# A change to a kernel

A Trainium2 kernel in raw Bass. Each change is traced through the code before it is run; then its result is given, and at the end why.

## The inputs

From the reference program:

~~~python
D_MODEL = 1024
BATCH = 1
SEQ = 512
DEPTH = 2
GRID_W = 64
CTX_LEN = 256
MLA_HEADS = 8
QK_NOPE = 64
QK_ROPE = 32
V_HEAD = 64
Q_LORA = 384
KV_LORA = 256
AXIS_ROPE = QK_ROPE // 2
ROPE_BASE = 10000.0
Q_BLOCK = 128
FNET_GROUPS = 4
FNET_GROUP_W = 64
FNET_W = FNET_GROUPS * FNET_GROUP_W
HYENA_W = 256
HYENA_CONV = 3
FILTER_EMB = 33
FILTER_ORDER = 64
DECAY_TARGET = 1e-2
FAST_DECAY_PCT = 0.3
SLOW_DECAY_PCT = 1.5
MLA_W = MLA_HEADS * V_HEAD
MIX_W = MLA_W + FNET_W + HYENA_W
OFF_Q = 0
OFF_KV = OFF_Q + Q_LORA
OFF_KR = OFF_KV + KV_LORA
OFF_F = OFF_KR + QK_ROPE
OFF_H = OFF_F + FNET_W
IN_W = OFF_H + 3 * HYENA_W
D_FF = 4 * D_MODEL
N_MOD = 6
EPS = 1e-6
N_MIXERS = 2
N_A_LAYERS = (DEPTH + 1) // 2
N_B_LAYERS = DEPTH // 2
HG_EXPAND = 128
HG_HEADS = D_MODEL // HG_EXPAND
HG_KDIM = HG_EXPAND
HG_VDIM = D_MODEL // HG_HEADS
HG_CHUNK = 32
ATT_HEAD_DIM = 128
ATT_HEADS = D_MODEL // ATT_HEAD_DIM
DILATED_GROUPS = ((128, 1), (512, 4), (2048, 16))
ROPE_THETA = 500000.0
def setup_inputs(seed=0):
    out = dict(first_inputs(seed))
    for name, value in second_inputs(seed + 1).items():
        if name != "x":
            out[name + "_2"] = value
    return out
def setup_inputs(seed=0):
    import zlib
    import numpy as np
    out = dict(_drawn_inputs(seed))
    spreads = {}
    factors = {'ctx': 3.389,
     'norm1_g': 2.864,
     'q_norm_g': 8.0,
     'kv_norm_g': 7.142,
     'hy_conv_b': 8.0,
     'hy_b1': 8.0,
     'hy_freq': 8.0,
     'hy_b2': 8.0}
    for name, (base, spread) in spreads.items():
        noise = np.random.default_rng([zlib.crc32(name.encode()), seed]).standard_normal(out[name].shape)
        drawn = base * np.exp(spread * noise) if base else spread * noise
        out[name] = jnp.asarray(drawn.astype(out[name].dtype))
    for name, factor in factors.items():
        out[name] = (out[name] * factor).astype(out[name].dtype)
    return out
~~~

## The kernel

This version passes the check below. Parts that the changes do not touch are left out, as marked.

~~~python
import itertools
import math
from contextlib import ExitStack, contextmanager
import numpy as np
import concourse.bass as bass
from concourse import mybir
F32 = mybir.dt.float32
F32R = mybir.dt.float32r
I32 = mybir.dt.int32
ALU = mybir.AluOpType
ACT = mybir.ActivationFunctionType
AX = mybir.AxisListType.X
P = 128
# ... lines 14 to 16 left out
T = LX + LC
X_COLS, C_COLS = (0, LX), (LX, T)
DEPTH = 2
EPS = 1e-6
HEADS, NOPE, ROPE, VDIM = 8, 64, 32, 64
QK = NOPE + ROPE
# ... lines 23 to 40 left out
BANKS = 8
# ... lines 42 to 49 left out
        self.sem = nc.alloc_semaphore(name)
        self.step, self.start, self.sent = step, 0, 0
        self.turn = None
# ... lines 53 to 56 left out
    def at(self, n):
        value = (self.start + n) * self.step
        return value if self.turn is None else value + self.turn[0] * (self.turn[1] * self.step)
# ... lines 60 to 69 left out
        def signal(key, name, step=1):
# ... lines 71 to 76 left out
        self.side = [Signal(nc, f"side_weights_landed_{s}", 16) for s in range(2)]
# ... lines 78 to 102 left out
        self.scores = signal("scores", "scores_ready")
        self.masked = signal("masked", "scores_masked")
        self.maxed = signal("maxed", "max_ready")
        self.exped = signal("exped", "exp_ready")
        self.recip = signal("recip", "reciprocal_ready")
        self.probs = signal("probs", "probs_ready")
        self.turned = signal("turned", "probs_transposed")
        self.probs_t = signal("probs_t", "transposed_probs_stored")
        self.mixed = signal("mixed", "values_mixed")
        self.stored = signal("stored", "heads_stored")
# ... lines 113 to 132 left out
        before = list(self.named)
# ... lines 134 to 142 left out
        before = {s: s.start for s in self.all()}
# ... lines 144 to 156 left out
class Split:
    def __init__(self, ctx, nc, name, shape):
        self.hi = ctx.enter_context(nc.sbuf_tensor(name + "_hi", shape, F32R))
# ... lines 160 to 169 left out
        self.w, self.s, self.c0, self.n, self.bias = w, s, c0, n, bias
class Unit:
    def __init__(self, src, kt, n, jobs):
        self.src, self.kt, self.n, self.jobs = src, kt, n, jobs
    def place(self, slot):
        return slot[:, 0:self.kt * self.n].rearrange("p (k n) -> p k n", k=self.kt)
# ... lines 176 to 181 left out
    def __init__(self, w, a, acts, kt, m, n, engine, evac, kind="keep", hidden=None, dst=None, needs=(),
                 after=(), weights_first=True, square=None, where=None, make=None, taken=None, unit=None,
                 ready=None):
        self.where = where
        self.unit, self.ready = unit, ready or {}
        self.make, self.taken = make, taken
        self.w, self.a, self.acts, self.kt, self.m, self.n = w, a, acts, kt, m, n
        self.engine, self.evac, self.kind, self.hidden, self.dst = engine, evac, kind, hidden, dst
        self.needs, self.after, self.weights_first = needs, after, weights_first
        self.square, self.wide, self.sums, self.by_pool, self.slow = square, None, None, False, False
# ... lines 192 to 197 left out
    for at in itertools.chain((BEFORE,), main):
# ... lines 199 to 215 left out
class Region:
    def __init__(self, S, M, slots, banks):
        self.S, self.M, self.slots, self.banks = S, M, slots, banks
        self.jobs, self.units, self.sides, self.taken = [], [], [], {}
        self.landed, self.loaded = [0] * RING, M.loaded
        M.loaded = 0
        self.held, self.slot_turn = {}, -1
        self.group_of = {}
        self.count = {"act": 0, "dve": 0}
# ... lines 225 to 263 left out
        self.banks, self.turn = banks, 0
# ... lines 265 to 278 left out
        S, M = self.S, self.M
# ... lines 280 to 287 left out
    def products(self, pe, j, k0, k1, base, share, cols=None, ready=None):
        S, M = self.S, self.M
# ... lines 290 to 314 left out
    def tensor(self, pe):
        self.split_seen = -1
        for j in self.jobs:
            if j in self.halved:
                jobs, needs = self.halved[j]
# ... lines 320 to 338 left out
    def square_sums(self, act, j):
        S = self.S
        y, _, g, acc, fresh = j.sums
# ... lines 342 to 351 left out
    def add_sums(self, pool, j):
        S = self.S
        y, x, _, acc, fresh = j.sums
        for sig, n in j.sums_after:
# ... lines 356 to 368 left out
        S, M = self.S, self.M
# ... lines 370 to 381 left out
        S, M, unit = self.S, self.M, self.units[u]
# ... lines 383 to 388 left out
        S, M = self.S, self.M
# ... lines 390 to 438 left out
        S, M, unit = self.S, self.M, self.units[u]
# ... lines 440 to 442 left out
    def vector(self, dve):
        S, M = self.S, self.M
# ... lines 445 to 450 left out
        for j in self.jobs:
# ... lines 452 to 463 left out
            if j.square and not j.by_pool:
                _, dst, fresh = j.square
# ... lines 466 to 470 left out
            if j.wide and not j.by_pool:
                _, dst, fresh, _ = j.wide
# ... lines 473 to 481 left out
    def emit(self, nc, ahead=()):
        self.M.loaded = len(ahead)
        with self.S.stage(nc) as block:
            @block.sync
            def _(sp):
# ... lines 487 to 492 left out
            def _(pe):
                weave(self.tensor(pe), [s.tensor(pe) for s in self.sides])
            @block.scalar
            def _(act):
                weave(self.scalar(act), [s.scalar(act) for s in self.sides])
            @block.vector
            def _(dve):
                weave(self.vector(dve), [s.vector(dve) for s in self.sides])
            @block.gpsimd
            def _(pool):
                weave(self.gpsimd(pool), [s.gpsimd(pool) for s in self.sides])
class NormThread(Thread):
    SUM_BANK = 7
    def __init__(self, R, src, a, b, width, scale, bias, split, start, squares, limit, gains=0, lag=1):
        self.S, self.M, self.src, self.a, self.b, self.width = R.S, R.M, src, a, b, width
        self.scale, self.bias, self.split, self.start, self.squares = scale, bias, split, start, squares
# ... lines 509 to 515 left out
    def needs(self):
        return {i * self.kk: [(self.S["norm_lo"], self.batch0 + i + 1)] for i in range(self.n_batches)}
    def at(self, step):
        return self.start + min(self.lag + step, self.limit)
# ... lines 520 to 526 left out
        S, M, n = self.S, self.M, self.first
# ... lines 528 to 534 left out
    def rstd(self, act, bank, summed, logged, ready, n):
        M, a, b = self.M, self.a, self.b
        act.wait_ge(summed.sem, summed.at(n + 1))
        act.activation(M.rs[:, a:b], M.ps[:, bank, 0:b - a], ACT.Ln, scale=1.0 / self.width,
                       bias=M.eps[:, 0:1]).then_inc(*logged.one)
# ... lines 540 to 542 left out
        S = self.S
# ... lines 544 to 547 left out
    def high_parts(self, act, step, pace=0.5):
        S, a, b = self.S, self.a, self.b
        for i in range(self.n_batches):
# ... lines 551 to 556 left out
            for k in range(self.kk):
                f = act.activation(scr[:, k, :], scr[:, k, :], ACT.Identity, scale=self.scale(ks.start + k, a),
                                   bias=self.bias(ks.start + k, a))
# ... lines 560 to 563 left out
        S, a, b = self.S, self.a, self.b
# ... lines 565 to 569 left out
        S = self.S
# ... lines 571 to 574 left out
        S, a, b = self.S, self.a, self.b
# ... lines 576 to 593 left out
class EntryNormThread(NormThread):
# ... lines 595 to 598 left out
    def turn(self):
        return self.at(0) + (0.3 if self.limit == 0 else 0)
    def tensor(self, pe):
        S, M, n, a, b = self.S, self.M, self.first, self.a, self.b
        half = a // (b - a)
        yield self.turn()
        for sig, value in ((S.sq_add, self.squares), (S["wide_add"], self.wides), (S["eps_ones"], 1)):
# ... lines 606 to 616 left out
        S, M, a, b = self.S, self.M, self.a, self.b
# ... lines 618 to 628 left out
        act.activation(rs, rs, ACT.Exp, scale=-0.5).then_inc(*S["norm_rstd"].one)
        act.wait_ge(S["entry_ln"].sem, S["entry_ln"].at(half + 1))
        act.activation(first, first, ACT.Exp, scale=-0.5).then_inc(*S["entry_rstd"].one)
# ... lines 632 to 634 left out
        S, M, a, b = self.S, self.M, self.a, self.b
# ... lines 636 to 653 left out
        self.y, self.last, self.sums = y, last, R.n_sums
# ... lines 655 to 660 left out
        S, M, n, a, b = self.S, self.M, self.post, self.a, self.b
# ... lines 662 to 675 left out
        S, M, n = self.S, self.M, self.post
# ... lines 677 to 686 left out
        act.activation(t, t, ACT.Exp, scale=-0.5).then_inc(*S["post_rstd"].one)
        yield from self.high_parts(act, 2, 1)
    def mean(self, dve):
        S, M, n, a, b = self.S, self.M, self.post, self.a, self.b
# ... lines 691 to 702 left out
        S, M, n, a, b = self.S, self.M, self.post, self.a, self.b
# ... lines 704 to 711 left out
        S = self.S
# ... lines 713 to 715 left out
        S, n = self.S, self.post
# ... lines 717 to 735 left out
class LeaveThread(Thread):
    def __init__(self, R, B, dst, border, half, start):
        self.R, self.S, self.M, self.tok, self.dst, self.border, self.start = R, R.S, R.M, B.tokens, dst, border, start
        self.half = half
        self.items = [(2 * half + t, kh) for t in range(2) for kh in range(2)]
        self.banks = (0, 1, 2, 3) if half else (6,) * 4
# ... lines 742 to 747 left out
        for name, count in (("left_by_dve", (n + 1) // 2), ("left_by_act", n // 2)):
            if count:
                eng.wait_ge(self.S[name].sem, self.S[name].at(count))
    def tensor(self, pe):
        S, M = self.S, self.M
        for i, ((t, kh), bank) in enumerate(zip(self.items, self.banks)):
# ... lines 754 to 760 left out
            for k in range(4):
                tr = pe.transpose(M.ps[:, bank, k * P:(k + 1) * P], M.x[:, 4 * kh + k, t * P:(t + 1) * P], M.ident[:, :])
            tr.then_inc(*S["leave_turned"].one)
    def keep(self, eng, i):
        S, M = self.S, self.M
        t, kh = self.items[i]
        eng.wait_ge(S["leave_turned"].sem, S["leave_turned"].at(self.n0 + i + 1))
        return self.tok[:, t, kh * 512:(kh + 1) * 512], M.ps[:, self.banks[i], :]
    def scalar(self, act):
        for i in (1, 3):
            yield self.start + i // 2
            to, src = self.keep(act, i)
            act.activation(to, src, ACT.Copy).then_inc(*self.S["left_by_act"].one)
# ... lines 774 to 779 left out
        S = self.S
# ... lines 781 to 787 left out
class SplitThread(Thread):
    def __init__(self, R, blocks, split, lo, hi, start, made=()):
        self.made = made
        self.S, self.blocks, self.split, self.lo, self.hi, self.start = R.S, blocks, split, lo, hi, start
# ... lines 792 to 794 left out
    def needs(self):
        return {k: [(self.S["block_lo"], self.first + n + 1)] for n, (k, _) in enumerate(self.blocks)}
    def scalar(self, act):
        yield self.start
        for sig, n in self.made:
            act.wait_ge(sig.sem, sig.at(n))
        for k, block in self.blocks:
            act.activation(self.split.hi[:, k, self.lo:self.hi], block, ACT.Copy).then_inc(*self.S["block_hi"].one)
    def vector(self, dve):
        S = self.S
# ... lines 805 to 809 left out
class SideThread(Thread):
    TURN_BANKS = (6, 5)
    WIDE = 512
    def __init__(self, R, plan, sw, sa, start, pitch, gains, lag=2, free=()):
        self.S, self.M, self.plan, self.sw, self.sa = R.S, R.M, plan, sw, sa
        self.gains, self.lag, self.free = gains, lag, free
        self.times, self.done = [start], [0]
        for side, _ in plan:
# ... lines 818 to 821 left out
    def at(self, u, k):
        at = self.times[u] + (self.times[u + 1] - self.times[u]) * k / KD
        for a, b in self.quiet:
            at += b - a if at > a else 0
        return at
# ... lines 827 to 830 left out
    def sync(self, sp):
        S, n = self.S, 4 * len(self.plan)
        for i in range(n):
# ... lines 834 to 836 left out
            if i == 0:
                for sig, value in self.free:
                    sp.wait_ge(sig.sem, sig.at(value))
# ... lines 840 to 846 left out
    def tensor(self, pe):
        S, M = self.S, self.M
        for u, (side, _) in enumerate(self.plan):
# ... lines 850 to 853 left out
            for c in range(side.n):
                sums = self.column(u, c)
                for b in range(4):
                    part = sums[:, b * P:(b + 1) * P] if len(sums.shape) == 2 else \
                        sums[:, b // 2, b % 2 * P:(b % 2 + 1) * P]
                    tr = pe.transpose(M.ps[:, self.TURN_BANKS[c], b * P:(b + 1) * P], part, M.ident[:, :])
            tr.then_inc(*S.side_turn.one)
    def vector(self, dve):
        S, M = self.S, self.M
        for u, (side, _) in enumerate(self.plan):
# ... lines 864 to 885 left out
        self.side = side
    def vector(self, dve):
        S, M, sides = self.side.S, self.side.M, self.side
        for u, (side, j) in enumerate(sides.plan):
# ... lines 890 to 906 left out
def feature_jobs(acts, kt, blocks, groups, engine, evac, m=P, k0=0, **more):
# ... lines 908 to 915 left out
def norm(nc, S, M, src, kt, width, groups, out, scale, bias=None, split=None, k0=0, add=None, summed=None):
# ... lines 917 to 919 left out
    with S.stage(nc) as block:
        @block.scalar
        def _(act):
# ... lines 923 to 928 left out
            for g, (a, b) in enumerate(groups):
                ln = act.activation(rs[:, a - lo:b - lo], M.ps[:, g, 0:b - a], ACT.Ln, scale=1.0 / width,
                                    bias=M.eps[:, 0:1])
            ln.then_inc(*S.act.one)
            act.wait_ge(S.act.sem, S.act.at(1))
            act.activation(rs[:, 0:w], rs[:, 0:w], ACT.Exp, scale=-0.5).then_inc(*S.rstd.one)
            for k in range(kt if add is None else 0):
# ... lines 936 to 943 left out
                if split:
                    act.wait_ge(S.scaled.sem, S.scaled.at(k + 1))
                    act.activation(split.hi[:, k0 + k, lo:hi], M.f[:, k % 2, 0:w], ACT.Copy).then_inc(*S.hi.one)
        @block.vector
        def _(dve):
# ... lines 949 to 970 left out
        def _(pe):
# ... lines 972 to 982 left out
def chain(eng, sig, ins):
    ins.then_inc(*sig.one)
    eng.wait_ge(sig.sem, sig.at(sig.sent))
def load(nc, S, pairs):
    with S.stage(nc) as block:
        @block.sync
        def _(sp):
# ... lines 990 to 1005 left out
    for _ in range(n):
# ... lines 1007 to 1009 left out
def w_in_units(io, M, h, l):
    def keep(e, acc, b, g):
        m = QK if b == 5 else P
        if b % 2 or l == 0:
            return e.activation(M.p[0:m, b, g[0]:g[1]], acc, ACT.Copy)
        return e.tensor_copy(M.p[0:m, b, g[0]:g[1]], acc)
    out = []
    for c0, blocks in [(512, [4, 5]), (256, [2, 3]), (0, [0, 1]), (OFF_F, [6, 7]), (OFF_H, [8, 9]),
                       (OFF_H + 256, [10, 11]), (OFF_H + 512, [12, 13])]:
        jobs = []
        for g in (C_COLS, X_COLS):
            for n, b in enumerate(blocks):
                if g == X_COLS or l < DEPTH - 1 or b in (3, 4, 5):
                    off, m = (64, QK) if b == 5 else (n * P, P)
                    jobs += feature_jobs(h, KD, [(b, off)], [g], "act" if b % 2 or l == 0 else "dve", keep, m)
        out.append((px_cut(io, l, c0), jobs))
    return out
def braid(threads):
    ahead = [[next(t, None), t] for t in threads]
    while True:
# ... lines 1030 to 1032 left out
        first = min(live, key=lambda a: a[0])
        first[0] = next(first[1], None)
def run_braided(nc, S, threads):
    with S.stage(nc, own=True) as block:
        @block.sync
        def _(sp):
            braid([t.sync(sp) for t in threads])
        @block.tensor
        def _(pe):
            braid([t.tensor(pe) for t in threads])
        @block.scalar
        def _(act):
            braid([t.scalar(act) for t in threads])
        @block.vector
        def _(dve):
            braid([t.vector(dve) for t in threads])
        @block.gpsimd
        def _(pool):
            braid([t.gpsimd(pool) for t in threads])
class BankOwners:
    def __init__(self, M):
        self.M, self.owner = M, {}
    def claim(self, pe, bank, *freed):
        for sig, n in self.owner.pop(bank, ()):
            pe.wait_ge(sig.sem, sig.at(n))
        self.owner[bank] = freed
class MixerBuffers:
    def __init__(self, nc, S, M, io, l, base):
        self.nc, self.S, self.M, self.io, self.l = nc, S, M, io, l
        self.banks = BankOwners(M)
        self.last = l == DEPTH - 1
        self.per_head = 2 if self.last else 3
        def sb(name, shape, kb):
            return nc.alloc_sbuf_tensor_at(f"{name}{l}", shape, F32, offset=base + int(1024 * kb))
        self.wkv = sb("mx_wkv", [P, 2, 2, HEADS * NOPE], 0)
        self.wq = sb("mx_wq", [P, 3, HEADS, P], 8)
        self.q = [sb(f"mx_q{b}_", [P, T], 20 + 6 * b) for b in range(2)]
        self.k = [sb(f"mx_k{b}_", [P, T], 23 + 6 * b) for b in range(2)]
        self.k.append(nc.alloc_sbuf_tensor_at(f"mx_k2_{l}", [P, T], F32, offset=M.slab + THIRD_KEY))
        self.v = sb("mx_v", [P, T // P, HEADS * VDIM], 32)
# ... lines 1073 to 1076 left out
        self.turned = sb("mx_roped", [P, LX], 97.5)
        self.probs = [M.sq[:, :, :].rearrange("p a n -> p (a n)").rearrange("p (k q) -> p k q", k=6),
                      sb("mx_probs", [P, 6, 2 * P], 80)]
        self.m = sb("mx_m", [P, 2, HY], 86)
        self.flat = M.ps[:, :, :].rearrange("p a b -> p (a b)")
# ... lines 1082 to 1090 left out
    def __init__(self, R, M, io, last_reader=None):
        self.S, self.M, self.io, self.last_reader = R.S, M, io, last_reader
        R.sides.append(self)
    def sync(self, sp):
        S, M = self.S, self.M
# ... lines 1096 to 1101 left out
class FourierThread(Thread):
    def __init__(self, X, sb, lo, length, banks, t_in, t_ch, t_tok, before=None):
        self.X, self.lo, self.length, self.nt, self.banks = X, lo, length, length // P, banks
        self.t_in, self.t_ch, self.t_tok, self.before = t_in, t_ch, t_tok, before
# ... lines 1106 to 1109 left out
        wide, short, np_ = self.half + 1, self.half - 1, self.nt // 2
        self.cos = [tok[:, i * wide:(i + 1) * wide] for i in range(np_ + 1)]
        at = (np_ + 1) * wide
# ... lines 1113 to 1118 left out
        X, S = self.X, self.X.S
# ... lines 1120 to 1125 left out
    def tensor(self, pe):
        X, S, M, nt = self.X, self.X.S, self.X.M, self.nt
# ... lines 1128 to 1139 left out
        for f in range(2):
# ... lines 1141 to 1155 left out
            mm.then_inc(*S["fourier_acc"].one)
    def vector(self, dve):
        S, M, n, h = self.X.S, self.X.M, self.length, self.half
        p = M.p[:, 6:8, self.lo:self.lo + n]
        yield self.t_ch - 1
        if self.before:
            dve.wait_ge(S["fourier_acc"].sem, S["fourier_acc"].at(self.f0))
# ... lines 1163 to 1172 left out
        for f in range(2):
            yield self.t_tok[f] + 1
            dve.wait_ge(S["fourier_acc"].sem, S["fourier_acc"].at(self.f0 + f + 1))
# ... lines 1176 to 1181 left out
            dve.tensor_tensor(to[:, n - 1:h:-1], cos, self.folded[:, f, 1:h], ALU.subtract)\
                .then_inc(*S["fourier_out"].one)
class LatentThread(Thread):
    def __init__(self, X, t_kv, t_q):
        self.X, self.t_kv, self.t_q = X, t_kv, t_q
        groups = [X_COLS] if X.last else [X_COLS, C_COLS]
        M = X.M
        self.parts = [(3, 2, KV_LORA, [X_COLS, C_COLS], lambda i: M.f[:, i, :], (4, 5), M.rs[:, :], "kv_norm_g"),
                      (0, 3, Q_LORA, groups, lambda i: X.q_squares[:, i, :], (6, 7), M.sq[:, 0, :], "q_norm_g")]
    def scalar(self, act):
        X, S, M = self.X, self.X.S, self.X.M
        yield 0.1
        for k0, n, _, groups, squares, _, _, _ in self.parts:
            w = groups[-1][1]
            for i in range(n):
                act.activation(squares(i)[:, 0:w], M.p[:, k0 + i, 0:w], ACT.Square).then_inc(*S["latent_sq"].one)
        yield self.t_kv + 0.5
        act.preload_act_table_set("natural_log")
        for part, (_, _, width, groups, _, banks, rs, _) in enumerate(self.parts):
# ... lines 1201 to 1204 left out
        for part, (_, _, _, groups, _, _, rs, _) in enumerate(self.parts):
            w = groups[-1][1]
            act.wait_ge(S["latent_ln"].sem, S["latent_ln"].at(part + 1))
            act.activation(rs[:, 0:w], rs[:, 0:w], ACT.Exp, scale=-0.5).then_inc(*S["latent_rstd"].one)
# ... lines 1209 to 1232 left out
class ValueThread(Thread):
    BANKS = (2, 3, 4, 5)
# ... lines 1235 to 1257 left out
    def scalar(self, act):
        X, S, M = self.X, self.X.S, self.X.M
        for t in range(T // P):
            yield self.start + 1.8 * (t + 1)
            act.wait_ge(S["values_acc"].sem, S["values_acc"].at(t + 1))
            act.activation(X.v[:, t, :], M.ps[:, self.BANKS[t % 4], :], ACT.Copy).then_inc(*S["values_kept"].one)
class KeyRopeThread(Thread):
    BANK = 6
    def __init__(self, X, t_in, start):
        self.X, self.t_in, self.start = X, t_in, start
    def sync(self, sp):
# ... lines 1269 to 1273 left out
        sp.dma_start(X.rope[NOPE:QK, :, :], tables[NOPE:QK]).then_inc(*landed.one)
        sp.dma_start(X.rope[QK:P, 1, :], tables[NOPE:QK, 1]).then_inc(*landed.one)
# ... lines 1276 to 1283 left out
    def vector(self, dve):
# ... lines 1285 to 1292 left out
        key = M.p[r, 5, 0:LX]
        dve.tensor_tensor(key, key, X.rope[r, 0, :], ALU.mult).then_inc(*S["key_rope_part"].one)
        dve.wait_ge(S["key_rope_part"].sem, S["key_rope_part"].at(2))
        for k in X.k[:2]:
            dve.tensor_tensor(k[r, 0:LX], key, X.turned[r, :], ALU.add).then_inc(*S["key_roped"].one)
            dve.tensor_copy(k[r, LX:T], M.p[r, 5, LX:T]).then_inc(*S["key_roped"].one)
class ThirdKeyThread(Thread):
    def __init__(self, X, start):
        self.X, self.start = X, start
    def gpsimd(self, pool):
        X, S = self.X, self.X.S
        r = slice(NOPE, QK)
        yield self.start
        pool.wait_ge(S["w_uq_swapped"].sem, S["w_uq_swapped"].at(1))
        pool.wait_ge(S["key_roped"].sem, S["key_roped"].at(2))
        pool.wait_ge(S["fourier_acc"].sem, S["fourier_acc"].at(2))
        pool.tensor_copy(X.k[2][r, :], X.k[0][r, :]).then_inc(*S["third_key_roped"].one)
class HeadThread(Thread):
    def __init__(self, X, head, start, banks):
        self.X, self.head, self.start, self.banks = X, head, start, banks
        self.keys = head % 2 == 0
        kept, accs = ((5, 1) if X.last else (6, 2)), ((3, 1) if X.last else (3, 2))
        before = lambda n: head // 2 * sum(n) + head % 2 * n[0]
        self.kept, self.n_kept = before(kept), kept[head % 2]
        self.accs = before(accs)
        X.heads.append(self)
    def needs(self):
        S, h = self.X.S, self.head
        more = [(S["third_key_roped"], 1)] if h == 2 else []
        return [(S["head_kept"], self.kept + self.n_kept), (S["head_roped"], h + 1)] + more
# ... lines 1323 to 1329 stand in the diff
            mm = pe.matmul(M.ps[:, bank, 0:b - a], X.wkv[:, k, 0, h * NOPE:(h + 2) * NOPE], M.p[:, 3 + k, a:b], start=k == 0,
                           stop=k == 1)
        return mm
    def tensor(self, pe):
        X, S, M, h = self.X, self.X.S, self.X.M, self.head
# ... lines 1335 to 1339 left out
        X.banks.claim(pe, a, (S["head_kept"], self.kept + 1), (S["head_rope_part"], 2 * h + 2))
# ... lines 1341 to 1343 left out
        if self.keys:
            X.banks.claim(pe, b, (S["head_kept"], self.kept + 3))
            self.key_part(pe, b, 0, LX).then_inc(*S["head_acc"].one)
        if self.keys or not X.last:
            X.banks.claim(pe, c, (S["head_kept"], self.kept + self.n_kept))
        if self.keys:
            mm = self.key_part(pe, c, LX, T)
        if not X.last:
            for k in range(3):
                mm = pe.matmul(M.ps[0:QK, c, LC:2 * LC], X.wq[:, k, h, 0:QK], M.p[:, k, LX:T], start=k == 0,
                               stop=k == 2)
        if self.keys or not X.last:
            mm.then_inc(*S["head_acc"].one)
    def scalar(self, act):
# ... lines 1358 to 1365 left out
        act.activation(q[0:NOPE, 0:LX], M.ps[0:NOPE, a, :], ACT.Copy, scale=scale).then_inc(*kept.one)
        if self.keys:
            yield self.start + 4.5
            act.wait_ge(S["head_acc"].sem, S["head_acc"].at(self.accs + 2))
            for n, k in enumerate(keys):
                act.activation(k[0:NOPE, 0:LX], M.ps[n * NOPE:(n + 1) * NOPE, b, :], ACT.Copy).then_inc(*kept.one)
# ... lines 1372 to 1374 left out
        if self.keys:
            for n, k in enumerate(keys):
                act.activation(k[0:NOPE, LX:T], M.ps[n * NOPE:(n + 1) * NOPE, c, 0:LC], ACT.Copy).then_inc(*kept.one)
        if not X.last:
            act.activation(q[0:QK, LX:T], M.ps[0:QK, c, LC:2 * LC], ACT.Copy, scale=scale).then_inc(*kept.one)
    def vector(self, dve):
# ... lines 1381 to 1389 left out
        else:
            dve.wait_ge(S["key_roped"].sem, S["key_roped"].at(4))
        part = S["head_rope_part"]
        dve.scalar_tensor_tensor(X.turned[r, :], M.ps[s, bank, :], scale, X.rope[s, 1, :], ALU.mult, ALU.mult)\
# ... lines 1394 to 1397 left out
        dve.tensor_tensor(q[r, 0:LX], q[r, 0:LX], X.turned[r, :], ALU.add).then_inc(*S["head_roped"].one)
class QueryWeights(Thread):
    def __init__(self, X, t_in):
        self.X, self.t_in = X, t_in
    def sync(self, sp):
        X, S = self.X, self.X.S
        yield self.t_in
        for k in range(3):
            src = X.io["w_uq"][X.l][k * P:(k + 1) * P, :].rearrange("p (h n) -> p h n", n=QK)
            sp.dma_start(X.wq[:, k, :, 0:QK], src).then_inc(*S.landing("w_uq_landed").one)
    def gpsimd(self, pool):
# ... lines 1409 to 1411 left out
        pool.wait_ge(landed.sem, landed.at(3))
        w = X.wq[:, :, :, :].rearrange("p k h n -> p (k h) n")
        halves = lambda c0: w[:, :, c0:c0 + ROPE].rearrange("p m (a b) -> p m a b", a=2)
        for half in range(2):
            to, src = slice(8 * half, 8 * half + 8), slice(8 - 8 * half, 16 - 8 * half)
# ... lines 1417 to 1558 stand in the diff
        self.t_in, self.t_conv, self.t_z, self.t_f, self.t_b = t_in, t_conv, t_z, t_f, t_b
        self.half = length // 2
        self.ta = sb("mx_ta", [P, self.nt // 2, 2, length], 44)
        self.ti = sb("mx_ti", [P, self.nt, 2, self.half], 52)
        self.uv = sb("mx_uv", [P, 2, length], 64)
        self.zt = sb("mx_zt", [P, self.nt, HY], 60)
# ... lines 1565 to 1573 left out
    def sync(self, sp):
# ... lines 1575 to 1582 left out
        sp.wait_ge(S["fourier_acc"].sem, S["fourier_acc"].at(2 if X.last else 4))
# ... lines 1584 to 1586 left out
    def tensor(self, pe):
        X, S, M, nt, length = self.X, self.X.S, self.X.M, self.nt, self.length
        yield self.t_z
        for b in range(2):
# ... lines 1591 to 1593 left out
            for t in range(nt):
                tr = pe.transpose(M.ps[:, bank, t * P:(t + 1) * P], self.uv[:, b, t * P:(t + 1) * P], M.ident[:, :])
            tr.then_inc(*S["hyena_turned"].one)
# ... lines 1597 to 1621 left out
    def scalar(self, act):
        S, M = self.X.S, self.X.M
        for b in range(2):
# ... lines 1625 to 1628 left out
            act.activation(self.zt[:, :, b * P:(b + 1) * P],
                           M.ps[:, 6 + b, 0:self.length].rearrange("p (t c) -> p t c", t=self.nt), ACT.Copy)\
# ... lines 1631 to 1640 left out
    def vector(self, dve):
        X, S, M = self.X, self.X.S, self.X.M
        m = X.m
        for n, b in enumerate((2, 4, 3, 5, 0, 1)):
            yield self.t_conv + n * self.length / 220
            self.convolve(dve, b)
            if b >= 4:
                dve.tensor_tensor(self.col(b), self.col(b - 2), self.col(b), ALU.mult).then_inc(*S["hyena_product"].one)
        yield self.t_z - 1.5
        dve.wait_ge(S["hyena_product"].sem, S["hyena_product"].at(self.z0 + 2))
        dve.wait_ge(S["fourier_acc"].sem, S["fourier_acc"].at(2 if X.last else 4))
        if self.before:
            dve.wait_ge(S["hyena_acc"].sem, S["hyena_acc"].at(self.z0))
        h, n = self.half, self.length
        for b in range(2):
            z = self.col(4 + b)
            dve.tensor_tensor(self.uv[:, b, 0:h], z[:, 0:h], z[:, n - 1:h - 1:-1], ALU.add)
            dve.tensor_tensor(self.uv[:, b, h:n], z[:, 0:h], z[:, n - 1:h - 1:-1], ALU.subtract)\
                .then_inc(*S["hyena_z"].one)
        for f in range(self.nt):
            yield self.t_f[f] + 3.5
            if f == 0:
                landed = S.landing("hyena_kf_landed")
                dve.wait_ge(landed.sem, landed.at(2 if self.before else 1))
                dve.wait_ge(S["fourier_acc"].sem, S["fourier_acc"].at(2 if X.last else 4))
# ... lines 1666 to 1671 left out
            k0, k1 = self.kf[:, f, 0, :], self.kf[:, f, 1, :]
            y0, y1 = self.yf[:, f, 0, :], self.yf[:, f, 1, :]
            step = S["conv_step"]
            dve.tensor_tensor(y0, zc, k0, ALU.mult)
            dve.tensor_tensor(m[:, 0, :], zs, k1, ALU.mult)
            dve.tensor_tensor(y1, zs, k0, ALU.mult)
# ... lines 1678 to 1680 left out
        for b in range(2):
# ... lines 1682 to 1693 left out
            dve.tensor_tensor(x0, z, x0, ALU.mult).then_inc(*S["hyena_out"].one)
# ... lines 1695 to 1764 left out
    def at(self, name, shape, n, dtype=F32):
        return self.nc.alloc_sbuf_tensor_at(name, shape, dtype, offset=self.kb(n))
SIDES_IN, SIDES_LATE = range(4, 10), range(10, 12)
SIDE_PITCH = 5.4, 5.2
def first_layer(nc, S, M, io, l, B=None):
    last = l == DEPTH - 1
# ... lines 1771 to 1820 left out
    with ExitStack() as ctx:
# ... lines 1822 to 1831 left out
        wide = SideThread.WIDE
# ... lines 1833 to 1858 left out
        mixed = SplitThread(R, [(k, M.p[:, b, 0:hi]) for k, b in enumerate((10, 11, 12, 13, 6, 7, 8, 9))], h, 0, hi, -1)
# ... lines 1860 to 1927 left out
class RotaryTableThread(Thread):
# ... lines 1929 to 1931 left out
    def sync(self, sp):
        S, M, B, io = self.S, self.M, self.B, self.io
        yield self.start - 2
        sig, n = self.free
        sp.wait_ge(sig.sem, sig.at(n))
# ... lines 1937 to 1940 left out
    def vector(self, dve):
# ... lines 1942 to 1944 left out
        sig, n = self.free
        dve.wait_ge(sig.sem, sig.at(n))
# ... lines 1947 to 1971 left out
class RecurrenceThread(Thread):
# ... lines 1973 to 1980 left out
    def tensor(self, pe):
# ... lines 1982 to 1989 left out
        for t in range(4):
            tr = pe.transpose(M.ps[:, 3, t * P:(t + 1) * P], B.ke[:, t * P:(t + 1) * P], M.ident[:, :])
# ... lines 1992 to 1994 left out
        for t in range(4):
            tr = pe.transpose(M.ps[:, 7, t * P:(t + 1) * P], B.vf[:, t * P:(t + 1) * P], M.ident[:, :])
# ... lines 1997 to 2184 left out
class DilatedThread(Thread):
# ... lines 2186 to 2194 left out
    def at(self, u, inside=0):
        ends = self.following if self.following else [self.ends[-1]] * self.STEPS
        return ends[u] + (0 if self.following else inside)
# ... lines 2198 to 2208 left out
    def tensor(self, pe):
# ... lines 2210 to 2212 left out
        for u in range(self.STEPS):
# ... lines 2214 to 2225 left out
            if 1 <= u <= self.ITEMS:
# ... lines 2227 to 2230 left out
                for k in range(T // P):
                    tr = pe.transpose(self.t_ps[:, k * P:(k + 1) * P], M.f[:, i % 2, k * P:(k + 1) * P],
# ... lines 2233 to 2279 left out
    def normalise(self, dve, i):
        S, M, base = self.S, self.M, self.n * self.ITEMS
        dve.wait_ge(S.exped.sem, S.exped.at(base + i + 1))
        dve.reciprocal(M.rsum[:, i:i + 1], M.esum[:, i:i + 1]).then_inc(*S.recip.one)
        dve.wait_ge(S.recip.sem, S.recip.at(base + i + 1))
        dve.tensor_scalar(M.f[:, i % 2, :], M.f[:, i % 2, :], M.rsum[:, i:i + 1], None, ALU.mult)\
            .then_inc(*S.probs.one)
# ... lines 2287 to 2343 left out
def dilated(R, io, h, B, normed):
# ... lines 2345 to 2348 left out
    heads, turned_before = [], [None] * GROUPS2
    for n in range(H2):
# ... lines 2351 to 2353 left out
        for g in range(GROUPS2):
            def keep(e, acc, s, part, g=g, qk=qk):
                if g:
                    return e.activation(in_residues(qk[:, 2 * g + s, :], part), by_residue(acc), ACT.Copy,
                                        scale=1.0 if s else P ** -0.5)
                return e.activation(qk[:, 2 * g + s, part[0]:part[1]], acc, ACT.Copy, scale=1.0 if s else P ** -0.5)
# ... lines 2360 to 2377 left out
        value, turn = [], []
        for g in range(GROUPS2):
# ... lines 2380 to 2384 left out
            def transposes(pe, acc, g=g):
                for t in range(4):
                    tr = pe.transpose(acc[:, t * P:(t + 1) * P], B.vf[:, g % 2, t * P:(t + 1) * P], M.ident[:, :])
# ... lines 2388 to 2398 left out
    last = []
# ... lines 2400 to 2579 left out
class VectorThread(Thread):
    BANK = 0
# ... lines 2582 to 2644 left out
class ModulationThread(Thread):
    SLOTS = 3
    WIDE = 512
    SUM_BANK, TURN_BANK = 0, 1
    def __init__(self, X, rows, start, pitch, n):
        self.X, self.rows, self.start, self.pitch, self.n = X, rows, start, pitch, n
    def at(self, u):
        return self.start + u * self.pitch
# ... lines 2653 to 2710 left out
class EntryRootThread(Thread):
    BANKS = (2, 3)
# ... lines 2713 to 2753 left out
class EnterThread(Thread):
    BANKS = (2, 3)
# ... lines 2756 to 2957 left out
def opening(nc, S, M, io):
    M.filters = {(l, n): nc.dram_tensor(f"filters_{l}_{n}", [P, n // P, 2, HY], F32, kind="Internal").ap()
                 for l, n in ((0, LX), (0, LC), (1, LX))}
    with ExitStack() as ctx:
        X = Opening(S, M, io)
        X.wm = ctx.enter_context(nc.sbuf_tensor("wm", [P, ModulationThread.SLOTS, KD // 2, ModulationThread.WIDE], F32))
        rows = ctx.enter_context(nc.sbuf_tensor("rows", [P, 4, P], F32))
# ... lines 2965 to 3079 left out
~~~

## The check

Each version is built for the chip and then run in the instruction-level simulator with its race detector on. The run must end, and the outputs must be finite and agree with the reference within bounds. A version can fail by a data race, a semaphore race, a deadlock, NaN or inf, wrong values, a read of memory that it has not written, or a refusal by the build. The simulator fills memory that was never written with NaN and refuses most reads of bytes that still belong to an earlier tile.

## Change 1, to the kernel above

~~~diff
--- before.py
+++ after.py
@@ -1323,7 +1323,7 @@
     def freed(self, eng):
         X = self.X
         if self.head >= 2:
-            eng.wait_ge(X.S.scores.sem, X.S.scores.at(X.per_head * (self.head - 1)))
+            eng.wait_ge(X.S.scores.sem, X.S.scores.at(2 * X.per_head * (self.head - 1)))
     def key_part(self, pe, bank, a, b):
         X, M, h = self.X, self.X.M, self.head
         for k in range(2):
@@ -1417,142 +1417,143 @@
             o = pool.tensor_copy(halves(QK)[:, :, :, to], halves(NOPE)[:, :, :, src])
         o.then_inc(*S["w_uq_swapped"].one)
 class AttendThread(Thread):
-    S_BANK, T_BANK, Y_BANK = 0, 3, 5
+    T_BANK, Y_BANK = 3, 5
     def __init__(self, X, start, width):
         self.X, self.start, self.width = X, start, width
         self.units = []
         for h in range(HEADS):
             self.units += [(h, i * 2 * P, 0, T) for i in range(2)] + ([] if X.last else [(h, LX, LX, LC)])
-    def at(self, u, inside):
-        return self.start + u * self.width + inside
-    def item(self, u, i):
-        w = self.units[u][3]
-        return self.X.flat[:, i * w:(i + 1) * w]
+        self.n_items = 2 * len(self.units)
+        self.t_ps = X.flat[:, self.T_BANK * 512:self.T_BANK * 512 + T]
+    def at(self, n, inside):
+        return self.start + n * self.width / 2 + inside
+    def wide(self, n):
+        return self.units[n // 2][3]
+    def item(self, n):
+        at = n % 2 * T
+        return self.X.flat[:, at:at + self.wide(n)]
+    def scores(self, pe, n):
+        X, S = self.X, self.X.S
+        u, i = n // 2, n % 2
+        h, q0, k0, w = self.units[u]
+        if n == 0:
+            for bank in (0, 1, 2):
+                X.banks.claim(pe, bank)
+            pe.wait_ge(S["key_roped"].sem, S["key_roped"].at(4))
+        if n >= 2:
+            pe.wait_ge(S.exped.sem, S.exped.at(n - 1))
+        if i == 0 and u % X.per_head == 0:
+            for sig, count in X.heads[h].needs():
+                pe.wait_ge(sig.sem, sig.at(count))
+        a = 0
+        while a < w:
+            at = i * T + a
+            c = min(w - a, 512 - at % 512)
+            mm = pe.matmul(X.flat[:, at:at + c], X.q[h % 2][0:QK, q0 + i * P:q0 + (i + 1) * P],
+                           X.k[h % 3][0:QK, k0 + a:k0 + a + c], start=True, stop=True)
+            a += c
+        mm.then_inc(*S.scores.one)
+    def turn(self, pe, n):
+        X, S, M, w = self.X, self.X.S, self.X.M, self.wide(n)
+        pe.wait_ge(S.probs.sem, S.probs.at(n + 1))
+        if n:
+            pe.wait_ge(S.probs_t.sem, S.probs_t.at(n))
+        else:
+            for bank in (3, 4):
+                X.banks.claim(pe, bank)
+        for j in range(w // P):
+            tr = pe.transpose(self.t_ps[:, j * P:(j + 1) * P], M.f[:, n % 2, j * P:(j + 1) * P], M.ident[:, :])
+        tr.then_inc(*S.turned.one)
+    def values(self, pe, u):
+        X, S, M = self.X, self.X.S, self.X.M
+        h, _, k0, w = self.units[u]
+        pe.wait_ge(S.probs_t.sem, S.probs_t.at(2 * u + 2))
+        if u:
+            pe.wait_ge(S.stored.sem, S.stored.at(u))
+        else:
+            X.banks.claim(pe, self.Y_BANK)
+            pe.wait_ge(S["values_kept"].sem, S["values_kept"].at(T // P))
+        for j in range(w // P):
+            side = j % 2 * VDIM
+            mm = pe.matmul(M.ps[side:side + VDIM, self.Y_BANK, 0:2 * P],
+                           X.v[:, k0 // P + j, h * VDIM:(h + 1) * VDIM], X.probs[u % 2][:, j, :],
+                           start=j < 2, stop=j >= w // P - 2)
+        mm.then_inc(*S.mixed.one)
     def tensor(self, pe):
-        X, S, M, units = self.X, self.X.S, self.X.M, self.units
-        t_ps = X.flat[:, self.T_BANK * 512:self.T_BANK * 512 + T]
-        def scores(u):
-            h, q0, k0, w = units[u]
-            if u == 0:
-                for bank in (0, 1, 2):
-                    X.banks.claim(pe, bank)
-                pe.wait_ge(S["key_roped"].sem, S["key_roped"].at(4))
-            else:
-                pe.wait_ge(S.exped.sem, S.exped.at(2 * u))
-            if u % X.per_head == 0:
-                for sig, n in X.heads[h].needs():
-                    pe.wait_ge(sig.sem, sig.at(n))
-            for i in range(2):
-                a = 0
-                while a < w:
-                    at = i * w + a
-                    n = min(w - a, 512 - at % 512)
-                    mm = pe.matmul(X.flat[:, at:at + n], X.q[h % 2][0:QK, q0 + i * P:q0 + (i + 1) * P],
-                                   X.k[h % 3][0:QK, k0 + a:k0 + a + n], start=True, stop=True)
-                    a += n
-            mm.then_inc(*S.scores.one)
-        def turn(u, i):
-            w = units[u][3]
-            n = 2 * u + i
-            pe.wait_ge(S.probs.sem, S.probs.at(n + 1))
-            if n:
-                pe.wait_ge(S.probs_t.sem, S.probs_t.at(n))
-            else:
-                for bank in (3, 4):
-                    X.banks.claim(pe, bank)
-            for j in range(w // P):
-                tr = pe.transpose(t_ps[:, j * P:(j + 1) * P], M.f[:, i, j * P:(j + 1) * P], M.ident[:, :])
-            tr.then_inc(*S.turned.one)
-        def values(u):
-            h, _, k0, w = units[u]
-            pe.wait_ge(S.probs_t.sem, S.probs_t.at(2 * u + 2))
-            if u:
-                pe.wait_ge(S.stored.sem, S.stored.at(u))
-            else:
-                X.banks.claim(pe, self.Y_BANK)
-                pe.wait_ge(S["values_kept"].sem, S["values_kept"].at(T // P))
-            for j in range(w // P):
-                mm = pe.matmul(M.ps[0:VDIM, self.Y_BANK, 0:2 * P], X.v[:, k0 // P + j, h * VDIM:(h + 1) * VDIM],
-                               X.probs[u % 2][:, j, :], start=j == 0, stop=j == w // P - 1)
-            mm.then_inc(*S.mixed.one)
-        for u in range(len(units) + 2):
-            yield self.at(u, 0)
-            if u < len(units):
-                scores(u)
-            if 1 <= u <= len(units):
-                turn(u - 1, 0)
-            if u >= 2:
-                values(u - 2)
-            if 1 <= u <= len(units):
-                turn(u - 1, 1)
+        for n in range(self.n_items + 4):
+            yield self.at(n, 0)
+            if n < self.n_items:
+                self.scores(pe, n)
+            if 2 <= n < self.n_items + 2:
+                self.turn(pe, n - 2)
+            if n >= 4 and n % 2 == 0:
+                self.values(pe, n // 2 - 2)
+    def keep(self, act, n):
+        X, S, w = self.X, self.X.S, self.wide(n)
+        u, i = n // 2, n % 2
+        act.wait_ge(S.turned.sem, S.turned.at(n + 1))
+        if i == 0 and u >= 2:
+            act.wait_ge(S.mixed.sem, S.mixed.at(u - 1))
+        if n == 2:
+            act.wait_ge(S["fourier_acc"].sem, S["fourier_acc"].at(2 if X.last else 4))
+        act.activation(X.probs[u % 2][:, 0:w // P, i * P:(i + 1) * P],
+                       self.t_ps[:, 0:w].rearrange("p (k q) -> p k q", q=P), ACT.Copy).then_inc(*S.probs_t.one)
+    def exponent(self, act, n):
+        S, M, w = self.X.S, self.X.M, self.wide(n)
+        act.wait_ge(S.maxed.sem, S.maxed.at(n + 1))
+        if n >= 2:
+            act.wait_ge(S.turned.sem, S.turned.at(n - 1))
+        act.activation(M.f[:, n % 2, 0:w], self.item(n), ACT.Exp, bias=M.nmax[:, n % 4:n % 4 + 1],
+                       accum_out=M.esum[:, n % 4:n % 4 + 1]).then_inc(*S.exped.one)
+    def place(self, u):
+        h, q0, _, _ = self.units[u]
+        r = h % 2 * VDIM
+        return r, self.X.M.p[r:r + VDIM, 10 + h // 2, q0:q0 + 2 * P]
+    def other_half(self, act, u):
+        X, S, M = self.X, self.X.S, self.X.M
+        h = self.units[u][0]
+        r, y = self.place(u)
+        act.wait_ge(S.mixed.sem, S.mixed.at(u + 1))
+        if h >= 4 and u % X.per_head == 0 and h % 2 == 0:
+            act.wait_ge(S["hyena_out"].sem, S["hyena_out"].at(2 if X.last else 4))
+        act.activation(y, M.ps[VDIM - r:P - r, self.Y_BANK, 0:2 * P], ACT.Copy).then_inc(*S["half_kept"].one)
     def scalar(self, act):
-        X, S, M, units = self.X, self.X.S, self.X.M, self.units
-        t_ps = X.flat[:, self.T_BANK * 512:self.T_BANK * 512 + T]
-        def keep(u, i):
-            w = units[u][3]
-            act.wait_ge(S.turned.sem, S.turned.at(2 * u + i + 1))
-            if i == 0 and u >= 2:
-                act.wait_ge(S.mixed.sem, S.mixed.at(u - 1))
-            if i == 0 and u == 1:
-                act.wait_ge(S["fourier_acc"].sem, S["fourier_acc"].at(2 if X.last else 4))
-            act.activation(X.probs[u % 2][:, 0:w // P, i * P:(i + 1) * P],
-                           t_ps[:, 0:w].rearrange("p (k q) -> p k q", q=P), ACT.Copy).then_inc(*S.probs_t.one)
-        def exponent(u, i):
-            w, n = units[u][3], 2 * u + i
-            act.wait_ge(S.maxed.sem, S.maxed.at(2 * u + 2))
-            if u:
-                act.wait_ge(S.turned.sem, S.turned.at(n - 1))
-            act.activation(M.f[:, i, 0:w], self.item(u, i), ACT.Exp, bias=M.nmax[:, n % 4:n % 4 + 1],
-                           accum_out=M.esum[:, n % 4:n % 4 + 1]).then_inc(*S.exped.one)
-        for u in range(len(units) + 1):
-            yield self.at(u, 3)
-            if u:
-                keep(u - 1, 0)
-            if u < len(units):
-                exponent(u, 0)
-                if u == 0:
-                    exponent(u, 1)
-            if u:
-                yield self.at(u, 3.5)
-                if u < len(units):
-                    exponent(u, 1)
-                keep(u - 1, 1)
+        for n in range(self.n_items + 5):
+            yield self.at(n, 3)
+            if n >= 5 and n % 2 == 1:
+                self.other_half(act, (n - 5) // 2)
+            if 2 <= n < self.n_items + 2:
+                self.keep(act, n - 2)
+            if n < self.n_items:
+                self.exponent(act, n)
+    def maximum(self, dve, n):
+        S, M = self.X.S, self.X.M
+        dve.wait_ge(S.scores.sem, S.scores.at(n + 1))
+        if n >= 4:
+            dve.wait_ge(S.probs.sem, S.probs.at(n - 3))
+        dve.tensor_reduce(M.nmax[:, n % 4:n % 4 + 1], self.item(n), AX, ALU.max, negate=True)\
+            .then_inc(*S.maxed.one)
+    def normalise(self, dve, n):
+        S, M, w = self.X.S, self.X.M, self.wide(n)
+        dve.wait_ge(S.exped.sem, S.exped.at(n + 1))
+        dve.reciprocal(M.rsum[:, n % 4:n % 4 + 1], M.esum[:, n % 4:n % 4 + 1]).then_inc(*S.recip.one)
+        dve.wait_ge(S.recip.sem, S.recip.at(n + 1))
+        dve.tensor_scalar(M.f[:, n % 2, 0:w], M.f[:, n % 2, 0:w], M.rsum[:, n % 4:n % 4 + 1], None,
+                          ALU.mult).then_inc(*S.probs.one)
+    def store(self, dve, u):
+        S, M = self.X.S, self.X.M
+        r, y = self.place(u)
+        dve.wait_ge(S["half_kept"].sem, S["half_kept"].at(u + 1))
+        dve.tensor_tensor(y, M.ps[r:r + VDIM, self.Y_BANK, 0:2 * P], y, ALU.add).then_inc(*S.stored.one)
     def vector(self, dve):
-        X, S, M, units = self.X, self.X.S, self.X.M, self.units
-        def maximum(u, i):
-            n = 2 * u + i
-            dve.wait_ge(S.scores.sem, S.scores.at(u + 1))
-            if n >= 4:
-                dve.wait_ge(S.probs.sem, S.probs.at(n - 3))
-            dve.tensor_reduce(M.nmax[:, n % 4:n % 4 + 1], self.item(u, i), AX, ALU.max, negate=True)\
-                .then_inc(*S.maxed.one)
-        def normalise(u, i):
-            n, w = 2 * u + i, units[u][3]
-            dve.wait_ge(S.exped.sem, S.exped.at(n + 1))
-            dve.reciprocal(M.rsum[:, n % 4:n % 4 + 1], M.esum[:, n % 4:n % 4 + 1]).then_inc(*S.recip.one)
-            dve.wait_ge(S.recip.sem, S.recip.at(n + 1))
-            dve.tensor_scalar(M.f[:, i, 0:w], M.f[:, i, 0:w], M.rsum[:, n % 4:n % 4 + 1], None,
-                              ALU.mult).then_inc(*S.probs.one)
-        def store(u):
-            h, q0, _, _ = units[u]
-            r = h % 2 * VDIM
-            dve.wait_ge(S.mixed.sem, S.mixed.at(u + 1))
-            if h >= 4 and u % X.per_head == 0 and h % 2 == 0:
-                dve.wait_ge(S["hyena_out"].sem, S["hyena_out"].at(2 if X.last else 4))
-            dve.tensor_copy(M.p[r:r + VDIM, 10 + h // 2, q0:q0 + 2 * P], M.ps[0:VDIM, self.Y_BANK, 0:2 * P])\
-                .then_inc(*S.stored.one)
-        for u in range(len(units) + 2):
-            yield self.at(u, 2.6)
-            if u < len(units):
-                maximum(u, 0)
-                maximum(u, 1)
-                normalise(u, 0)
-            if u >= 2:
-                yield self.at(u, 3.4)
-                store(u - 2)
-            if u < len(units):
-                yield self.at(u, 3.6)
-                normalise(u, 1)
+        for n in range(self.n_items + 5):
+            yield self.at(n, 2.6)
+            if n < self.n_items:
+                self.maximum(dve, n)
+            if 1 <= n <= self.n_items:
+                self.normalise(dve, n - 1)
+            if n >= 5 and n % 2 == 1:
+                self.store(dve, (n - 5) // 2)
 class HyenaThread(Thread):
     def __init__(self, X, sb, lo, length, t_in, t_conv, t_z, t_f, t_b, before=None):
         self.X, self.lo, self.length, self.nt, self.before = X, lo, length, length // P, before
~~~

### Trace

1. Hunks in order.
 - `freed`: the target on `scores` becomes `2 * per_head * (head - 1)`.
 - Constructor: `S_BANK` goes; `n_items`, `t_ps` (banks 3-4) and a per-item `at` come in.
 - `item(n)`: starts at float `n % 2 * T` of `flat`; it was `i * w`.
 - `scores`: one increment per item, waiting on `exped.at(n - 1)`.
 - `turn`: works two items behind.
 - `values`: even key blocks sum into partitions 0-63 of bank 5, odd ones into 64-127.
 - `keep`, `exponent`: per item; the wait on `maxed` falls from `2 * u + 2` to `n + 1`.
 - `other_half`: new ACT copy of half of bank 5 into `M.p`, raising `half_kept`; it takes over the `hyena_out` wait.
 - `maximum`, `normalise`: per item; `store` becomes an add in place.

2. Count in `freed`. Head 2 with per_head 3 waits for 6 items, which is head 0's three units of two items. Head 3 waits for 12, heads 0 and 1. Buffer `q[h % 2]` was last read by head h-2. For `k[h % 3]`, an even head writes h%3 and (h+1)%3, and the latter's last reader is head h-2. The count matches the new one-increment-per-item rate.

3. Does the new order deadlock? At n=0: scores(0), max(0), exp(0). At n=1: scores(1) has no exped wait; DVE does max(1), then normalise(0), which needs exped 1 from ACT's exp(0). At n=2: scores(2) needs exped 1; turn(0) needs probs 1, already issued; ACT keep(0) needs turned 1; exp(2) needs maxed 3 and turned 1. At n=4: values(0) needs probs_t 2, from keep(1) at ACT step 3. At n=5: other_half(0) needs mixed 1, store(0) needs half_kept 1. At n=6: values(1) needs stored 1, from step 5. Middle, n=20: values(8) needs probs_t 18 from keep(17) at step 19, and stored 8 from store(7) at step 19.
 Last, with 24 units and 48 items: values(23) runs at n=50 and PE's range ends at 51; other_half(23) and store(23) run at n=51+... (n-5)/2=23 gives n=51, and the range is 53. With 16 units, n_items 32, the last pair is at n=35 and the range is 37. All units are served and every wait points backwards.

4. SBUF reuse. `M.f[:, n % 2]` is rewritten by exp(n) after turned n-1, which is turn(n-2). `nmax` and `esum` have four slots: max(n) waits for probs n-3, hence normalise(n-4), which followed exp(n-4); exp(n) follows max(n). `rsum` is read and rewritten under that same wait. `X.probs[u % 2]` is rewritten after mixed u-1, which is values(u-2). The `fourier_acc` wait at n=2 is the old one at u=1, i=0. These close.

5. Bank 5. Blocks j=0 and j=1 each have start. Does the second clear the first's bits? The Trainium skill's PSUM page puts the cleared zone at bank × written 32-partition quadrants; quadrants 0-1 and 2-3 are disjoint, so no. With w=256, w//P=2: both blocks start and stop. With w=768, j=0,2,4 and 1,3,5. The increment is on the last matmul, and matmuls complete in program order. Output start partitions 0 and 64 are legal.

6. `place`. For even h, r=0: ACT copies partitions 64-127 to y at 0-63 and DVE adds 0-63. For odd h, r=64: ACT copies 0-63, DVE adds 64-127. The sum is whole. DVE takes one PSUM input, and the SBUF operand and output start at the same partition. ACT's read precedes DVE's through `half_kept`, and values(u+1) waits for stored u+1, so bank 5 never has two engines.

7. The destination has a new writer. `other_half` writes `M.p` blocks 10-13 from ACT; formerly only DVE did. For heads 0-3 there is no hyena wait, and HyenaThread's `self.col(b - 2)` for b=4,5 is read on DVE. If these columns are blocks 10 and 11, the order rests on the product preceding, in DVE's queue, a normalise that leads to mixed 1. `col` and the start times are left out, so this stays open. Blocks 12-13 have the `hyena_out` wait on ACT before the copy.

8. Score banks. LX=512, LC=256, T=768; a bank holds 512 floats. Item 0 is floats 0-767: bank 0 and the first half of bank 1. Item 1 is 768-1535: the second half of bank 1 and bank 2. The split for item 1 is c=min(768, 512-256)=256 in bank 1, then 512 in bank 2. Is anything written out of its bank? No. Are bytes overwritten early? Scores(n) waits for exped n-1, item n-2, the same bytes; its max came earlier. Byte-wise this holds.

9. Does anything keep engines apart in bank 1? Scores(0) raises `scores` to 1; DVE's `dve.wait_ge(S.scores.sem, S.scores.at(n + 1))` opens for n=0 and max(0) reads floats 0-767. On PE, scores(1) follows directly: `if n >= 2` exempts it from any exped wait, and its first matmul writes 768-1023, bank 1, all 128 partitions. No semaphore links it to max(0) or exp(0). Formerly the one increment came after both items were written, so DVE could not enter while PE wrote.

10. Middle trip, n=3: scores(3) waits for exped 2 (item 1). Item 2 sits in floats 0-767; its max and exp may be reading bank 1 while scores(3) writes 768-1023. Nothing orders them.

11. ACT against DVE: exp(0) opens on maxed 1 and reads bank 1; max(1) opens on scores 2 and reads bank 1 at 768-1023. The old `maxed.at(2 * u + 2)` made ACT wait until both maxima were over; that wait has gone. The PSUM page states that any two of the three engines in one bank × quadrant at once collide, disjoint columns and read against read included.

12. Does the third unit of the first layer escape? Its w is 256: even items occupy bank 0, odd ones 768-1023 in bank 1, so within that unit no bank is shared. The 768-wide units do not escape.

13. Ranking. Counts, queue order, SBUF slots, bank 5 and the sum of halves hold. The fault met first is bank 1: scores(1) on PE against max(0) on DVE, at the first item pair, then exp(n) against max(n+1) in every wide unit. The open point of step 7 would also be a race. What could spare the version is a detector that compares only bytes. The forecast is a PSUM bank conflict.

Verdict before the run: it fails with a data race (chance of passing: 35 in 100).

### Result

The version failed with a data race.

~~~text
PsumBankConflict: PSUM bank conflict (core 0): DVE READ(ps) and the earlier PE WRITE(ps) both use PSUM bank 1, partitions 0-31, and nothing orders them: the earlier instruction is PE instruction #954 and engine DVE is only synchronized with PE instructions through #953.
Prior Instruction I-2164 :  PE Matmult out=[dt.float32@ps_set+768:[[4096, 128], [1, 256]]] in=[dt.float32@mx_k0_0_1998_set:[[768, 96], [1, 256]], dt.float32@mx_q0_0_1996_set+128:[[768, 96], [1, 128]]] start_tensor_calc=True stop_tensor_calc=True tile_size=(128, 128) tile_position=(0, 0) 
Current Instruction I-3518 : DVE TensorReduce wait:S[scores_ready]>=1 out=[dt.float32@nmax_set:[[4, 128], [1, 1]]] in=[dt.float32@ps_set:[[4096, 128], [1, 768]]] op=AluOpType.max axis=AxisListType.X negate=True  update:S[max_ready]++1
~~~

## Trying a fix

Step 9 found it: PE #954, writing 256 columns from `ps_set+768`, is `scores(1)`; DVE's 768-column read behind `scores_ready>=1` is `max(0)`. The bank-1 write must wait for the previous item's exponent, which also closes steps 10 and 11; narrow units are exempt by step 12.

~~~diff
--- before.py
+++ after.py
@@ -1450,4 +1450,6 @@
             at = i * T + a
             c = min(w - a, 512 - at % 512)
+            if n and w > 512 and at // 512 == 1:
+                pe.wait_ge(S.exped.sem, S.exped.at(n))
             mm = pe.matmul(X.flat[:, at:at + c], X.q[h % 2][0:QK, q0 + i * P:q0 + (i + 1) * P],
                            X.k[h % 3][0:QK, k0 + a:k0 + a + c], start=True, stop=True)
~~~

`exped` n follows `max(n-1)` and `exp(n-1)`, so PE enters bank 1 after both, and `max(n)` follows through `scores`. From n=3, `turn(n-2)` already waits for `keep(n-3)`, just before `exp(n-1)` in ACT's step. The risks are a deadlock where `freed` in the last layer now stands one ACT step too early, and step 7's open overwrite. A pass is likelier than not. Chance of passing: 66 in 100.

The patched version failed with a data race.

~~~text
RaceCondition: Single-core race (core 0)
WRITE(mx_uv0x_2013) without proper synchronization with prior op READ(mx_fold0c_2017) which is DVE instruction #363, but this WRITE is only synchronized with DVE instructions through #361.
Prior Instruction I-3547 : DVE TensorTensor out=[dt.float32@p_747_set+6143:[[10752, 128], [-1, 127]]] in=[dt.float32@ps_set+3585:[[4096, 128], [1, 127]], dt.float32@mx_fold0c_2017_set+257:[[512, 128], [1, 127]]] op=AluOpType.subtract  update:S[lower_exp]++1
Current Instruction I-3553 : DVE TensorTensor out=[dt.float32@mx_uv0x_2013_set+256:[[1024, 128], [1, 256]]] in=[dt.float32@p_747_set+9216:[[10752, 128], [1, 256]], dt.float32@p_747_set+9727:[[10752, 128], [-1, 256]]] op=AluOpType.subtract  update:S[hyena_z]++1
~~~

### A second try, on top of the first

No bank conflict is reported now; the first fault appears gone, with another showing. DVE #363 is FourierThread's `f=1` subtract: `p` column 6143 is block 7, column 767, and it reads `mx_fold0c` from 257. Hyena's second `uv` write overwrites those bytes, though DVE is synchronized only through #361. Before it HyenaThread waits on `hyena_product` and `fourier_acc`; the latter counts the PE sums feeding #363, not the completion of its fold read. DVE's queue order alone does not satisfy the detector here. Likely the old per-unit DVE order put a covering wait, such as one on `recip`, between these threads; the new per-item yields moved it. A repair can wait for #363's own increment, `fourier_out` in the code, printed as `lower_exp`, likely a reused semaphore. The wait before `uv` also covers this thread's later DVE writes.

~~~diff
--- before.py
+++ after.py
@@ -1651,4 +1651,5 @@
                 dve.tensor_tensor(self.col(b), self.col(b - 2), self.col(b), ALU.mult).then_inc(*S["hyena_product"].one)
         yield self.t_z - 1.5
+        dve.wait_ge(S["fourier_out"].sem, S["fourier_out"].at(2 if X.last else 4))
         dve.wait_ge(S["hyena_product"].sem, S["hyena_product"].at(self.z0 + 2))
         dve.wait_ge(S["fourier_acc"].sem, S["fourier_acc"].at(2 if X.last else 4))
~~~

Each Fourier thread's printed loop raises `fourier_out` twice, so the targets 2 and 4 match `fourier_acc`. #363 stands earlier in DVE's queue, so this wait can be met in the first layer. The risks are an unprinted extra increment, a last-layer order that issues the fold after `uv`, and another same-engine order that the shifted yields broke, step 7's among them. A pass is slightly likelier than not. Chance of passing: 56 in 100.

The patched version passed the check.

The check passed, which confirms both orders in the simulator; the patched version was not run on a chip. The patch cures both faults and keeps the per-item pipeline. A wide item's bank 1 matmul now waits for the previous item's exponent, giving up that overlap. "narrow units are exempt by step 12" is too short: an odd narrow item also writes bank 1, and `exped.at(n - 1)` covers its last wide user.

## Why change 1 failed

The deciding rule, from the Trainium skill's PSUM page, is that two engines in one bank × quadrant at once collide even at disjoint columns. Before the change, `scores` rose once, after both items were written, `maxed.at(2 * u + 2)` held ACT until both maxima were over, and `exped.at(2 * u)` held the next unit's writes until both exponents were over. A chip would be harmed whenever the accesses overlap: error 1004 and wrong reads (not run).

The second fault has another rule: the detector wants the earlier read's completion ordered before a write of the same bytes, and here DVE's queue order alone did not satisfy it. The wait on `fourier_acc` covers the PE sums, not the DVE read that follows them; `fourier_out` covers that read. What covered it before the change is not shown: it may have been the old order of the threads' instructions, which rests on left-out start times, or a wait that the change rewrote. No run shows whether a chip, which takes both instructions from one queue, would be harmed by this second fault.

The trace in hindsight. The forecast was right. Step 9 decided it; step 8 supplied the arithmetic. Steps 10 and 11 name further bank 1 pairs, which no run showed separately; the patched version orders them too. The trace missed the second fault: step 13 lets queue order hold, but the change also moved AttendThread's DVE instructions among those of the Fourier and Hyena threads, and that pair was never traced. Step 2 rests on left-out lines for which keys an even head writes. Step 6's "bank 5 never has two engines" is argued only for the attention thread, since the banks of several other threads are left out. Step 7's doubt about `self.col(b - 2)` was left unedited, and the patched version passed, so the check found no race there; why stays in left-out lines. The first result settles step 13's doubt whether the detector compares only bytes: between two engines in PSUM it works by bank and partitions.

To carry over. When a change splits one semaphore increment over two PSUM items into one per item, work out each item's banks as well as its bytes: an item that ends in the middle of a bank shares it with its neighbour if that one starts in the same bank, and the old joint increment may have been the only order between the engines. When it also moves yields, look again at overlaid buffers of the other threads: a wait on the producer of a reader's input does not cover the read.
